# A change to a kernel

A Trainium2 kernel in Tile. Each change is traced through the code before it is run; then its result is given, and at the end why.

## The inputs

From the reference program:

~~~python
D_MODEL = 1024
BATCH = 1
SEQ = 128
DEPTH = 2
DEC_BATCH = 1
DEC_SEQ = 512
PAST_LEN = 128
GRID_W = 64
W_A = D_MODEL // 2
N_POOL_GROUPS = 4
POOL_GROUP = W_A // N_POOL_GROUPS
POOL_HALF = (1, 2, 4, 8)
N_HEADS_B = 8
HEAD_DIM_B = (D_MODEL // 2) // N_HEADS_B
W_B = N_HEADS_B * HEAD_DIM_B
WIN_H = 8
WIN_W = 16
W_C = D_MODEL // 2
W_D = D_MODEL // 2
CONV_C = 3
CONV_D = 31
N_EVEN = (DEPTH + 1) // 2
N_ODD = DEPTH // 2
IN_EVEN = 2 * W_A + 4 * W_B
IN_ODD = 4 * W_C + 3 * W_D
EPS = 1e-6
kernel_name = "hybrid_pool_natten_conv_dit_step"
_drawn_inputs = setup_inputs
def setup_inputs(seed: int = 0) -> dict:
    key = jax.random.key(seed)
    ks = jax.random.split(key, 24)
    nrm = lambda k, s: jax.random.normal(k, s, jnp.float32)
    D = D_MODEL
    return {
        "x_prompt": nrm(ks[0], (BATCH, SEQ, D)),
        "x_sample": nrm(ks[1], (DEC_BATCH, DEC_SEQ, D)),
        "cache_k": nrm(ks[2], (DEC_BATCH, N_EVEN, N_HEADS_B, PAST_LEN, HEAD_DIM_B)),
        "cache_v": nrm(ks[3], (DEC_BATCH, N_EVEN, N_HEADS_B, PAST_LEN, HEAD_DIM_B)),
        "c": nrm(ks[4], (DEC_BATCH, D)),
        "c_ctx": nrm(ks[5], (D,)),
        "norm_g": 1.0 + 0.02 * nrm(ks[6], (DEPTH, D)),
        "w_mod": 0.5 * D ** -0.5 * nrm(ks[7], (DEPTH, D, 3 * D)),
        "b_mod": 0.02 * nrm(ks[8], (DEPTH, 3 * D)),
        "w_in_even": D ** -0.5 * nrm(ks[9], (N_EVEN, D, IN_EVEN)),
        "w_pool": POOL_GROUP ** -0.5 * nrm(ks[10], (N_EVEN, N_POOL_GROUPS, POOL_GROUP, POOL_GROUP)),
        "pool_scale": 1.0 + 0.1 * nrm(ks[11], (N_EVEN, W_A)),
        "rpb": 0.1 * nrm(ks[12], (N_EVEN, N_HEADS_B, 2 * WIN_H - 1, 2 * WIN_W - 1)),
        "w_out_even": (W_A + W_B) ** -0.5 * nrm(ks[13], (N_EVEN, W_A + W_B, D)),
        "w_in_odd": D ** -0.5 * nrm(ks[14], (N_ODD, D, IN_ODD)),
        "conv_c": CONV_C ** -0.5 * nrm(ks[15], (N_ODD, CONV_C, W_C)),
        "conv_d": CONV_D ** -0.5 * nrm(ks[16], (N_ODD, CONV_D, W_D)),
        "conv_d_b": 0.02 * nrm(ks[17], (N_ODD, W_D)),
        "ln_g": 1.0 + 0.02 * nrm(ks[18], (N_ODD, W_D)),
        "ln_b": 0.02 * nrm(ks[19], (N_ODD, W_D)),
        "w_out_odd": (W_C + W_D) ** -0.5 * nrm(ks[20], (N_ODD, W_C + W_D, D)),
        "final_g": 1.0 + 0.02 * nrm(ks[21], (D,)),
    }
def setup_inputs(seed=0):
    import zlib
    import numpy as np
    out = dict(_drawn_inputs(seed))
    spreads = {}
    factors = {'cache_k': 6.021,
     'cache_v': 5.076,
     'norm_g': 2.86,
     'pool_scale': 3.759,
     'rpb': 64.0,
     'conv_d_b': 26.039,
     'ln_g': 64.0,
     'ln_b': 64.0,
     'final_g': 7.36}
    for name, (base, spread) in spreads.items():
        noise = np.random.default_rng([zlib.crc32(name.encode()), seed]).standard_normal(out[name].shape)
        drawn = base * np.exp(spread * noise) if base else spread * noise
        out[name] = __import__('jax').numpy.asarray(drawn.astype(out[name].dtype))
    for name, factor in factors.items():
        out[name] = (out[name] * factor).astype(out[name].dtype)
    return out
~~~

## The kernel

This version passes the check below. Parts that the changes do not touch are left out, as marked.

~~~python
from contextlib import ExitStack
from functools import partial
import numpy as np
import concourse.bacc as bacc
import concourse.bass as bass
import concourse.tile as tile
from concourse import mybir
from concourse.bass_utils import run_bass_kernel_spmd
from concourse.masks import make_identity
F32 = mybir.dt.float32
F32R = mybir.dt.float32r
BF16 = mybir.dt.bfloat16
AF = mybir.ActivationFunctionType
ALU = mybir.AluOpType
ET = mybir.EngineType
AX = mybir.AxisListType
P = 128
D = 1024
NK = 8
TP = 128
TS = 512
T = TP + TS
H0 = 384
# ... lines 24 to 31 stand in the diff
HD = 64
EPS = 1e-6
# ... lines 34 to 39 stand in the diff
SMALL = [
    ("norm_g", 2 * NK), ("b_mod", 2 * 3 * NK), ("pool_scale", 4), ("conv_c", 4 * 3),
    ("conv_d", 4 * 31), ("conv_d_b", 4), ("ln_g", 4), ("ln_b", 4), ("final_g", NK), ("mask_i", 32), ("mask_e", 2),
]
OFF = {}
_o = 0
for _n, _s in SMALL:
    OFF[_n] = (_o, _o + _s)
    _o += _s
NSMALL = _o
def build(nc, tc, ctx, a):
    V, S, G, PE = nc.vector, nc.scalar, nc.gpsimd, nc.tensor
    PS = bass.MemoryType.PSUM
    const = ctx.enter_context(tc.tile_pool(name="const", bufs=1))
    hpool = ctx.enter_context(tc.tile_pool(name="hpool", bufs=1))
    opool = ctx.enter_context(tc.tile_pool(name="opool", bufs=16))
    wpool = ctx.enter_context(tc.tile_pool(name="wpool", bufs=4))
    cond = const.tile([P, 2 * NK], F32, name="cond")
    small = const.tile([P, NSMALL], F32, name="small")
    def sm(name):
        lo, hi = OFF[name]
        return small[:, lo:hi]
    def view(t, off, dims):
        return bass.AP(tensor=t.tensor, offset=t.offset + off, ap=[list(t.ap[0])] + [list(d) for d in dims])
    def two(t, n):
        return t.rearrange("p (a b) -> p a b", b=n)
    conds = const.tile([P, NK, 32], F32, name="conds")
    G.memset(conds, 0.0)
    eps = const.tile([P, 1], F32, name="eps")
    G.memset(eps, EPS)
    eps2 = const.tile([P, 1], F32, name="eps2")
    ones = const.tile([P, P], F32, name="ones")
    G.memset(ones, 1.0 / D)
    warm = ones.bitcast(BF16)
    sel = const.tile([P, 4, P], F32, name="sel")
    G.memset(sel, 0.0)
    for g in range(4):
        G.memset(sel[32 * g:32 * g + 1, g, :], 1.0)
# ... lines 78 to 80 left out
    G.tensor_tensor(view(fold, 0, [[2, 2], [1, 2]]), view(ident, 0, [[32, 2], [1, 2]]), view(ident, 64, [[32, 2], [1, 2]]),
                    op=ALU.add)
    mod = [const.tile([P, 3, NK, 2], F32, name=f"mod{l}") for l in range(2)]
# ... lines 84 to 86 left out
    def behind(op, prev):
        tc.add_manual_dep(op.ins, prev.ins.name,
                          mybir.DependencyInfo(mybir.DependencyClass.NoSync, mybir.DependencyReason.DATA), reason="order")
    pins = []
    roots = []
    def split(hi, lo, src):
        op = S.copy(hi, src)
        for prev in pins:
            behind(op, prev)
        V.tensor_tensor(lo, src, hi.bitcast(F32), op=ALU.subtract)
    def dma_w(src, eng=S):
        raw = wpool.tile([P, D], F32, name="w_raw", bufs=2)
        eng.dma_start(raw, src)
        return raw
    def split_w(raw):
        hi = wpool.tile([P, D], F32R, name="w_hi")
        lo = wpool.tile([P, D], F32R, name="w_lo")
        split(hi, lo, raw)
        return hi, lo
    order = [a["w_in_even"][m] for m in (4, 0, 5, 1, 6, 2, 7, 3)]
    order += [a["w_v"][:, k * D:(k + 1) * D] for k in range(4)]
    order += [a["w_in_even"][m + i] for i in range(4) for m in (8, 12)] + [a["w_in_even"][23]]
    order += [a["w_out_even"][m] for m in range(NK)]
    order += [a["w_in_odd"][m] for m in (20, 16, 21, 17, 22, 18, 23, 19)]
# ... lines 111 to 120 stand in the diff
        live.append(ready.pop(0))
        if more:
            ahead()
        return live[-1]
    def ahead_behind(op):
        pins.append(op)
        ahead()
        pins.clear()
    def mm_k(ps, w, x_hi, x_lo, k, first, last, hs_=(0, 1)):
        hi, lo = w
        ks = slice(k * P, (k + 1) * P)
        trips = ((hi, x_hi), (hi, x_lo), (lo, x_hi))
        for i, (ww, xx) in enumerate(trips):
            for hf in hs_:
                t0, t1 = HALVES[hf]
                PE.matmul(ps[:, PB + t0:PB + t1], ww[:, ks], xx[k][:, t0:t1],
                          start=(first and i == 0), stop=(last and i == 2))
    def mtile(pool, x_hi, x_lo, more=True):
        w = next_w(len(live), more)
        ps = pool.tile([P, 1024], F32, name="mm")
# ... lines 141 to 143 left out
    def full(ps):
        return ps[:, PB:PB + T]
    def ps_sample(ps):
        return view(ps, PB, [[384, 2], [1, 256]])
    def ps_prompt(ps):
        return ps[:, PB + 256:PB + 384]
    def tok_sample(t):
        return view(t, 0, [[384, 2], [1, 256]])
    SEGS = ((0, slice(256, 384)), (1, None))
    def seg_view(t, seg):
        return tok_sample(t) if seg is None else t[:, seg]
    def stat_add(stat, acc, n, on, first, last):
        w = n // 4
        for g in range(4):
            PE.matmul(stat[32 * g:32 * g + 32, 0:w], on[:, 0:32], acc[:, g * w:(g + 1) * w], start=first, stop=last,
                      tile_position=(0, 32 * g))
    def rsqrt_bcast(stat, rs, bc, n, scale=1.0):
        w = n // 4
        roots.append(S.activation(rs[:, 0:w], stat[:, 0:w], AF.Sqrt, bias=eps, scale=scale))
        op = V.reciprocal(rs[:, 0:w], rs[:, 0:w])
        for g in range(4):
            PE.matmul(bc(g, w), sel[:, g, :], rs[:, 0:w], start=True, stop=True)
        return op
    bm = [sm("b_mod").rearrange("p (l j k) -> p l j k", l=2, j=3)[:, l] for l in range(2)]
    ng = [sm("norm_g").rearrange("p (l k) -> p l k", l=2)[:, l] for l in range(2)]
    def mod_scale(l, k0, n):
        V.scalar_tensor_tensor(hs[l][:, k0:k0 + n, :], mod[l][:, 1, k0:k0 + n, :], 1.0,
                               ng[l][:, k0:k0 + n].unsqueeze(2).broadcast_to([P, n, 2]), op0=ALU.add, op1=ALU.mult)
    def make_h(l, k, xr, tmp):
        h = tmp.tile([P, T], F32, name="h32")
        for c, seg in SEGS:
            S.activation(seg_view(h, seg), seg_view(xr, seg), AF.Identity, bias=mod[l][:, 0, k, c:c + 1],
                         scale=hs[l][:, k, c:c + 1])
        S.copy(h_hi[k], h)
        return h
    w_in = a["w_in_even"]
    gb = [None] * 4
    ga = [None] * 4
    def silu_gb(ps, name):
        t = opool.tile([P, T], F32, name=name, tag="o")
        S.activation(t, full(ps), AF.Silu)
        return t
    def natural(t, mh):
        return view(t, 32 * mh, [[8, 4], [GW, 8], [1, 8]])
    def grouped(ps, mh):
        return view(ps, PB + 384 * mh, [[64, 4], [8, 8], [1, 8]])
    def silu_ga(ps, name):
        t = opool.tile([P, T], F32, name=name, tag="o")
        for mh in range(2):
            S.activation(natural(t, mh), grouped(ps, mh), AF.Silu)
        S.activation(t[:, TS:T], ps_prompt(ps), AF.Silu)
        return t
    modc = ExitStack()
    modp = modc.enter_context(tc.tile_pool(name="modp", bufs=2, side="right"))
# ... lines 198 to 203 stand in the diff
        if len(wts) < len(todo):
            wt = modp.tile([P, D], F32, name="wt")
            nc.sync.dma_start(wt, a["w_modT"][todo[len(wts)]])
            wts.append(wt)
    def fill_mod(n):
        for _ in range(min(n, len(todo))):
            dma_wt()
# ... lines 211 to 218 stand in the diff
                if j == 1:
                    mod_scale(l, 0, NK)
    pmm = ctx.enter_context(tc.tile_pool(name="pmm", bufs=2, space=PS))
    with ExitStack() as st:
        sp = st.enter_context(tc.tile_pool(name="start", bufs=1))
        tmp = st.enter_context(tc.tile_pool(name="starttmp", bufs=2))
        pp = st.enter_context(tc.tile_pool(name="startps", bufs=1, space=PS))
        st.enter_context(tc.manual_schedule(engines={ET.PE, ET.Activation, ET.DVE, ET.SP}))
        wm_f = a["w_mod"]
        def load_mod(d, n=2):
            for j in range(n):
                t = tmp.tile([P, NK, P], F32, name="wm", bufs=11)
                nc.sync.dma_start(t.rearrange("p k n -> p (k n)"), wm_f[len(wms) % 2, d])
                wms.append(t)
# ... lines 233 to 241 left out
        raws.append(dma_w(w_in[21], nc.sync))
# ... lines 243 to 246 left out
        def keep_warm(n):
            for _ in range(n):
                PE.matmul(bc[:, 0:256], warm[:, 0:P], warm, start=True, stop=True)
        S.activation(conds[:, :, 0:2], two(cond, 2), AF.Silu)
        S.activation(eps2, conds[:, 0, 2:3], AF.Sqrt, bias=eps)
# ... lines 252 to 260 left out
        bc2 = two(bc, 512)[:, :, 0:320]
        S.activation(rs, mtr[:, 0:160], AF.Sqrt, bias=eps)
        V.reciprocal(rs, rs)
        keep_warm(6)
        def mod_rows(d):
            acc = macc()
            for k in range(NK):
                for j in range(2):
                    g = 2 * (k % 2) + j
                    PE.matmul(acc[32 * g:32 * g + 32, 0:P], conds[:, k, :], wms[2 * d + j][:, k, :],
# ... lines 271 to 274 left out
        def mod_fin(d, rows):
            PE.matmul(mtr[:, 384:388], rows, fold, start=True, stop=True)
            V.tensor_tensor(mod[0][:, 0:2, d, :], two(mtr[:, 384:388], 2),
                            bm[0][:, 0:2, d].unsqueeze(2).broadcast_to([P, 2, 2]), op=ALU.add)
            mod_scale(0, d, 1)
        def xr(k):
            V.tensor_tensor(two(xk[k], 320), two(xk[k], 320), bc2 if k < 2 else two(r0, 320), op=ALU.mult)
# ... lines 282 to 284 left out
        def lo(k):
            V.tensor_tensor(h_lo[k], h32[k], h_hi[k].bitcast(F32), op=ALU.subtract)
        def warm_up(n):
            for _ in range(n):
                PE.matmul(mtr[:, 160:288], warm[:, 0:P], warm[:, 0:P], start=True, stop=True)
        rows = mod_rows(0)
        for g in range(4):
            PE.matmul(bc[:, (g // 2) * 512 + (g % 2) * 160:(g // 2) * 512 + (g % 2 + 1) * 160], sel[:, g, :], rs,
# ... lines 293 to 295 left out
        first = [split_w(raws[0])]
        load_mod(2, 1)
        raws.append(dma_w(w_in[22], nc.sync))
# ... lines 299 to 301 left out
        fps = [pmm.tile([P, 1024], F32, name="mm") for _ in range(2)]
# ... lines 303 to 313 left out
        first.append(split_w(raws[1]))
# ... lines 315 to 319 left out
        S.copy(two(r0, 320), bc2)
        fps.append(pp.tile([P, 1024], F32, name="mm"))
# ... lines 322 to 325 left out
        first.append(split_w(raws[2]))
# ... lines 327 to 331 left out
        cb = a["condb"]
        nc.sync.dma_start(condb, bass.AP(tensor=cb.tensor, offset=cb.offset, ap=[[0, P], [1, 2 * D]]))
        dma_wt()
        raws.append(dma_w(order.pop(0), nc.sync))
# ... lines 336 to 342 left out
        for k in range(2, NK):
# ... lines 344 to 347 left out
            if k == NK - 2:
                ready.append(split_w(raws[3]))
# ... lines 350 to 353 left out
            if k == 4:
                S.activation(condb, condb, AF.Silu)
# ... lines 356 to 358 left out
        for i in range(3):
            gb[i] = silu_gb(fps[i], f"gb{i}")
    attc = ExitStack()
    att = attc.enter_context(tc.tile_pool(name="att", bufs=2))
    ctxv = att.tile([P, 512], F32, name="ctxv", bufs=1)
    vt = att.tile([P, 5, 512], F32, name="vt", bufs=1)
    NB = 2
    bias = [att.tile([P, 1280], F32, name=f"bias{j}", bufs=1) for j in range(NB)]
    mps = ExitStack()
    ps_s = mps.enter_context(tc.tile_pool(name="ps_s", bufs=2, space=PS))
    ps_t = mps.enter_context(tc.tile_pool(name="ps_t", bufs=1, space=PS))
    ps_o = mps.enter_context(tc.tile_pool(name="ps_o", bufs=1, space=PS))
    mixc = ExitStack()
    mix = mixc.enter_context(tc.tile_pool(name="mix", bufs=2))
    rf = a["rpb"]
    for j in range(NB):
# ... lines 375 to 407 stand in the diff
    nc.sync.dma_start(wp, a["w_pool"])
    def pool_mixer(g):
        half = (1, 2, 4, 8)[g]
        u = mix.tile([P, UW], F32, name="u", bufs=1)
        inv = mix.tile([P, T], F32, name="inv", bufs=1)
        iv = a["inv"][g]
        nc.sync.dma_start(inv, bass.AP(tensor=iv.tensor, offset=iv.offset, ap=[[0, P], [1, T]]))
        for z in (slice(0, U0), slice(U0 + TS, U1), slice(U1 + TP, UW)):
            G.memset(u[:, z], 0.0)
        ps = mtile(pmm, h_hi, h_lo, False)
        for mh in range(2):
            S.copy(natural(u[:, U0:U0 + TS], mh), grouped(ps, mh))
        op = S.copy(u[:, U1:U1 + TP], ps_prompt(ps))
        ahead_behind(op)
        cur, w = u, 1
        while w < 2 * half:
            nx = mix.tile([P, UW], F32, name="ub", bufs=2)
            V.tensor_tensor(nx[:, 0:UW - 2 * w + 1], cur[:, 0:UW - 2 * w + 1], cur[:, w:UW - w + 1], op=ALU.add)
            cur, w = nx, 2 * w
        p = mix.tile([P, T], F32, name="pp")
        for j, (c, seg) in enumerate(SEGS):
            o, n = ((U1, TP), (U0, TS))[j]
            pv, ivv = seg_view(p, seg), seg_view(inv, seg)
            wsum, uu = cur[:, o - half:o - half + n], u[:, o:o + n]
            if seg is None:
                wsum, uu = two(wsum, 256), two(uu, 256)
            V.tensor_tensor(pv, wsum, ivv, op=ALU.mult)
            V.tensor_tensor(pv, pv, uu, op=ALU.subtract)
        return p
    def pool_out(g, p):
        ps = pmm.tile([P, 1024], F32, name="mm")
        for t0, t1 in HALVES:
            PE.matmul(ps[:, PB + t0:PB + t1], wp[:, g, :], p[:, t0:t1], start=True, stop=True)
        ao = mix.tile([P, T], F32, name="ao", bufs=1)
        sc = sm("pool_scale")[:, g:g + 1]
        V.scalar_tensor_tensor(tok_sample(ao), ps_sample(ps), sc, two(ga[g][:, 0:TS], 256), op0=ALU.mult, op1=ALU.mult)
        V.scalar_tensor_tensor(ao[:, 256:384], ps_prompt(ps), sc, ga[g][:, TS:T], op0=ALU.mult, op1=ALU.mult)
        hi = opool.tile([P, T], F32R, name="o_hi", tag="o")
        lo = opool.tile([P, T], F32R, name="o_lo", tag="o")
        split(hi, lo, ao)
        o_hi[g], o_lo[g] = hi, lo
    o_hi = [None] * NK
    o_lo = [None] * NK
    fill_mod(FILL_P[0])
    pend = None
    for g in range(4):
        ga[g] = silu_ga(mtile(pmm, h_hi, h_lo), f"ga{g}")
        fill_mod(FILL_P[1 + 2 * g])
        p = pool_mixer(g)
# ... lines 457 to 462 stand in the diff
    vps.append(pmm.tile([P, 1024], F32, name="mm")[:, 0:512])
    vsl = [slice(0, 128), slice(128, 256), slice(384, 512), slice(512, 640), slice(256, 384)]
    for k2 in range(4):
        fill_mod(FILL_V[k2])
        hi, lo = next_w(len(live))
        for k in (2 * k2, 2 * k2 + 1):
            whi, wlo = (t[:, (k % 2) * 512:(k % 2) * 512 + 512] for t in (hi, lo))
            for c in range(5):
                for n, (xx, ww) in enumerate(((h_hi, whi), (h_hi, wlo), (h_lo, whi))):
                    PE.matmul(vps[c], xx[k][:, vsl[c]], ww, start=(k == 0 and n == 0), stop=(k == NK - 1 and n == 2))
        if k2 == 1:
            pool_out(*pend)
    for c in range(5):
        S.copy(vt[:, c, :], vps[c])
    nc.sync.dma_start(a["out_v"], vt[:, 4, :])
    nc.sync.dma_start(ctxv, a["cache_v"])
# ... lines 479 to 537 stand in the diff
        sume = atp.tile([P, 2], F32, name="sume2")
        sn = atp.tile([P, 256], F32, name="snp", bufs=1)
        s2 = two(sn, P)
        spp = [ps_s.tile([P, 512], F32, name="ps_s") for _ in range(2)]
        for hh in range(2):
            PE.matmul(spp[hh][:, 0:P], c["q32"][HR[hh]], c["k32"][HR[hh]], start=True, stop=True)
            V.tensor_reduce(mx[:, hh:hh + 1], spp[hh][:, 0:P], axis=AX.X, op=ALU.max)
        V.tensor_scalar(mx, mx, -1.0, None, op0=ALU.mult)
        for hh in range(2):
            S.activation(s2[:, hh, :], spp[hh][:, 0:P], AF.Exp, bias=mx[:, hh:hh + 1], scale=1.0,
                         accum_out=sume[:, hh:hh + 1])
        rc = atp.tile([P, 2], F32, name="rc2")
        V.reciprocal(rc, sume)
        V.tensor_tensor(s2, s2, rc.unsqueeze(2).broadcast_to([P, 2, P]), op=ALU.mult)
        c["snp"] = sn
    def flip(pool, sn, n, name="pt"):
# ... lines 554 to 560 stand in the diff
        c = st_[i]
        if b == 0:
            c["po"] = ps_o.tile([P, 512], F32, name="ps_o")
        keys = ((0, 1, -1), (1, -1, 2), (-1, 2, 3), (0, -1, 3))[b]
        for n, k in enumerate(keys):
            for hh in range(2):
                h = 2 * i + hh
                vv = (ctxv if k < 0 else vt[:, k, :])[:, h * HD:(h + 1) * HD]
                PE.matmul(c["po"][HR[hh], b * P:(b + 1) * P], vv, c["pts"][b][hh][:, n * P:(n + 1) * P],
                          start=(n == 0), stop=(n == 2))
    def values_prompt(i):
        c = st_[i]
        pop = ps_s.tile([P, 512], F32, name="ps_s")
        for hh in range(2):
            h = 2 * i + hh
            PE.matmul(pop[HR[hh], 0:P], vt[:, 4, h * HD:(h + 1) * HD], c["ptp"][:, hh * P:(hh + 1) * P], start=True,
                      stop=True)
        popc = atp.tile([P, P], F32, name="popc", bufs=1)
        S.copy(popc, pop[:, 0:P])
        c["popc"] = popc
    def gate_b(i):
        c = st_[i]
        po = c["po"]
        bo = atp.tile([P, T], F32, name="bo", bufs=1)
        V.tensor_tensor(bo[:, 256:384], c["popc"], gb[i][:, 256:384], op=ALU.mult)
        for rh in range(2):
            r0_ = 32 * rh
            for m0 in (1, 4):
                V.tensor_tensor(view(bo, 384 * rh + 8 * m0, [[8, 3], [GW, 4], [1, 8]]),
                                view(po, 64 * (m0 - 1) + r0_, [[64, 3], [8, 4], [1, 8]]),
                                view(gb[i], 64 * m0 + (128 if m0 > 3 else 0) + r0_, [[64, 3], [8, 4], [1, 8]]), op=ALU.mult)
            V.tensor_tensor(view(bo, 384 * rh, [[56, 2], [GW, 4], [1, 8]]),
                            view(po, 384 + r0_, [[64, 2], [8, 4], [1, 8]]),
                            view(gb[i], r0_, [[576, 2], [8, 4], [1, 8]]), op=ALU.mult)
        hi = opool.tile([P, T], F32R, name="o_hi", tag="o")
        lo = opool.tile([P, T], F32R, name="o_lo", tag="o")
        split(hi, lo, bo)
        o_hi[4 + i], o_lo[4 + i] = hi, lo
# ... lines 599 to 623 stand in the diff
            if k < NK - 1:
                yield
        gb3_in(ps)
        yield
# ... lines 628 to 687 stand in the diff
    lp = ctx.enter_context(tc.tile_pool(name="lp", bufs=2))
    pl3 = ctx.enter_context(tc.tile_pool(name="pl3", bufs=1, space=PS))
    pst = ctx.enter_context(tc.tile_pool(name="pst", bufs=1, space=PS))
    class Rot:
        n = 1
        def tile(self, *args, **kw):
            self.n += 1
            return (pl3 if self.n % 3 == 2 else pmm).tile(*args, **kw)
    pl = Rot()
    x2 = [lp.tile([P, T], F32, name=f"x2_{k}", bufs=1) for k in range(NK)]
    def reload_x(m):
# ... lines 699 to 702 left out
    def finish(l, m, ps, res, hs_):
        g = mod[l][:, 2, m, :]
        out = x2[m]
        if len(hs_) == 2:
            segs = ((0, ps_prompt(ps), out[:, 256:384], res[:, 256:384]),
                    (1, ps_sample(ps), tok_sample(out), tok_sample(res)))
        elif hs_[0] == 0:
            segs = tuple((c, ps[:, PB + a0:PB + a1], out[:, a0:a1], res[:, a0:a1]) for c, a0, a1 in ((0, 256, 384), (1, 0, 256)))
        else:
            segs = ((1, ps[:, PB + H0:PB + T], out[:, H0:T], res[:, H0:T]),)
        for c, p_, o_, r_ in segs:
            V.scalar_tensor_tensor(o_, p_, g[:, c:c + 1], r_, op0=ALU.mult, op1=ALU.add)
# ... lines 715 to 719 left out
        if m == NK - 1:
            return sq, V.tensor_tensor(sq, out[:, t0:t1], out[:, t0:t1], op=ALU.mult)
        S.activation(sq, out[:, t0:t1], AF.Square)
        V.tensor_tensor(accs[:, t0:t1], accs[:, t0:t1], sq, op=ALU.add)
# ... lines 724 to 728 left out
        return bc[:, 0:t1 - t0], op
    NG = 3
    def out_proj(l, res_of, emit):
        if not early:
            live.clear()
            ws = [next_w() for _ in range(3)]
            early.extend(pl.tile([P, 1024], F32, name="mm") for _ in ws)
            for ks in (range(4), range(4, NK)):
                for w, ps in zip(ws, early):
                    for k in ks:
                        mm_k(ps, w, o_hi, o_lo, k, k == 0, k == NK - 1)
# ... lines 740 to 746 stand in the diff
        res = [res_of(m) for m in ms]
        pss = [pl.tile([P, 1024], F32, name="mm") for _ in ms]
        later = []
        for hf, (t0, t1) in enumerate(HALVES):
            for n, m in enumerate(ms):
                if m == NK - 1:
                    for step in later[:-2]:
                        step()
                    later = later[-2:]
                for k in range(NK):
                    mm_k(pss[n], ws[n], o_hi, o_lo, k, k == 0, k == NK - 1, (hf,))
# ... lines 758 to 761 left out
            if l == 1 and hf == 1:
                spare = pl.tile([P, 1024], F32, name="mm")
                for _ in range(18):
                    PE.matmul(spare[:, 0:128], warm[:, 0:P], warm[:, 0:P], start=True, stop=True)
# ... lines 766 to 769 left out
            if later:
                with tc.issue_after(op.ins):
                    later.pop(0)()
            bc, op = norm_half(hf, stat, sq, bc)
            if later:
                with tc.issue_after(op.ins):
                    for step in later:
                        step()
            if l == 1 and hf == 0:
                later = emit(0, bc)
            else:
                for step in emit(hf, bc):
                    step()
    def emit_h(hf, bc):
        t0, t1 = HALVES[hf]
        def step(k):
            xr = lp.tile([P, H0], F32, name="xr2")
            segs = ((1, 0, 256), (0, 256, 384)) if hf == 0 else ((1, H0, T),)
            for c, a0, a1 in segs:
                b0, b1 = a0 - t0, a1 - t0
                V.scalar_tensor_tensor(xr[:, b0:b1], x2[k][:, a0:a1], hs[1][:, k, c:c + 1], bc[:, b0:b1],
                                       op0=ALU.mult, op1=ALU.mult)
            for c, a0, a1 in segs:
                S.activation(h_hi[k][:, a0:a1], xr[:, a0 - t0:a1 - t0], AF.Identity, bias=mod[1][:, 0, k, c:c + 1])
            for c, a0, a1 in segs:
                V.scalar_tensor_tensor(h_lo[k][:, a0:a1], xr[:, a0 - t0:a1 - t0], mod[1][:, 0, k, c:c + 1],
                                       h_hi[k][:, a0:a1].bitcast(F32), op0=ALU.add, op1=ALU.subtract)
        return [partial(step, k) for k in range(NK)]
# ... lines 798 to 800 left out
    fill_mod(99)
    modc.close()
    lq = ctx.enter_context(tc.tile_pool(name="lq", bufs=2))
    gl = [lq.tile([P, GWD], F32, name=f"gl{i}", bufs=1) for i in range(4)]
    G1 = PADC + TS + PADC
    for i in range(4):
        for z in (slice(0, PADC), slice(PADC + TS, G1), slice(G1 + TP, GWD)):
            G.memset(gl[i][:, z], 0.0)
    def glu(i, psb, psa):
        sg = lq.tile([P, T], F32, name="sg", tag="tmp")
        sig = S.activation(sg, full(psb), AF.Sigmoid)
        V.tensor_tensor(two(gl[i][:, PADC:PADC + TS], 256), ps_sample(psa), tok_sample(sg), op=ALU.mult)
        V.tensor_tensor(gl[i][:, G1:G1 + TP], ps_prompt(psa), sg[:, 256:384], op=ALU.mult)
        return sig
    lead = (20, 16, 21)
    live.clear()
    ws = [next_w() for _ in lead]
    lps = [pl.tile([P, 1024], F32, name="mm") for _ in lead]
# ... lines 819 to 823 left out
    pins.append(glu(0, lps[0], lps[1]))
    ps = mtile(pl, h_hi, h_lo)
    pins.clear()
# ... lines 827 to 830 left out
    cc = sm("conv_c").rearrange("p (i w) -> p i w", w=3)
# ... lines 832 to 838 left out
    CW = 1 + TS + 1 + TP + 1
    for i in range(4):
        psc = mtile(pl, h_hi, h_lo)
        cs = lq.tile([P, T], F32, name="cs", tag="tmp")
        S.copy(cs, full(psc))
        pc = lq.tile([P, CW], F32, name="pc", bufs=1)
        for z in (0, TS + 1, CW - 1):
            G.memset(pc[:, z:z + 1], 0.0)
        psx = mtile(pl, h_hi, h_lo)
        V.tensor_tensor(two(pc[:, 1:1 + TS], 256), ps_sample(psx), tok_sample(cs), op=ALU.mult)
        V.tensor_tensor(pc[:, 2 + TS:2 + T], ps_prompt(psx), cs[:, 256:384], op=ALU.mult)
        c3 = lq.tile([P, CW - 2], F32, name="c3", bufs=1)
        S.activation(c3, pc[:, 0:CW - 2], AF.Copy, scale=cc[:, i, 0:1])
        for w in (1, 2):
            V.scalar_tensor_tensor(c3, pc[:, w:w + CW - 2], cc[:, i, w:w + 1], c3, op0=ALU.mult, op1=ALU.add)
        psg = mtile(pl, h_hi, h_lo)
        sgc = lq.tile([P, T], F32, name="sgc", tag="tmp")
        S.activation(sgc, full(psg), AF.Silu)
        psb = mtile(pl, h_hi, h_lo)
        co = lq.tile([P, T], F32, name="co", tag="tmp")
        V.tensor_tensor(co, full(psb), sgc, op=ALU.mult)
        V.tensor_tensor(tok_sample(co), tok_sample(co), two(c3[:, 0:TS], 256), op=ALU.mult)
        V.tensor_tensor(co[:, 256:384], co[:, 256:384], c3[:, TS + 1:T + 1], op=ALU.mult)
        put_o(i, co)
    def gate_d(i):
        psg = mtile(pl, h_hi, h_lo)
        gd[i] = opool.tile([P, T], F32, name="gd", tag="o")
        S.activation(gd[i], full(psg), AF.Silu)
    for i in range(3):
        gate_d(i)
    cd = sm("conv_d").rearrange("p (i w) -> p i w", w=31)
    cv = []
    for i in range(4):
        z = lp.tile([P, TG], F32, name="cv", tag=f"cv{i}", bufs=1)
        V.tensor_scalar(z, gl[i][:, 0:TG], cd[:, i, 0:1], sm("conv_d_b")[:, i:i + 1], op0=ALU.mult, op1=ALU.add)
        for w in range(1, 31):
            V.scalar_tensor_tensor(z, gl[i][:, w:w + TG], cd[:, i, w:w + 1], z, op0=ALU.mult, op1=ALU.add)
        cv.append(z)
    GH = ((0, TG // 2), (TG // 2, TG))
    def total(name, parts):
        acc = lq.tile([P, TG], F32, name="lnacc", bufs=1)
        V.tensor_tensor(acc, parts[0], parts[1], op=ALU.add)
        V.tensor_tensor(acc, acc, parts[2], op=ALU.add)
        V.tensor_tensor(acc, acc, parts[3], op=ALU.add)
# ... lines 883 to 885 left out
    for t0, t1 in GH:
        ps = pst.tile([P, 512], F32, name="bc")
        PE.matmul(ps[:, 0:t1 - t0], ones, mu[:, t0:t1], start=True, stop=True)
        for i in range(4):
            V.scalar_tensor_tensor(cv[i][:, t0:t1], ps[:, 0:t1 - t0], -2.0, cv[i][:, t0:t1], op0=ALU.mult, op1=ALU.add)
# ... lines 891 to 893 left out
    for t0, t1 in GH:
# ... lines 895 to 899 left out
        for i in range(4):
            V.tensor_tensor(cv[i][:, t0:t1], cv[i][:, t0:t1], bc[:, 0:t1 - t0], op=ALU.mult)
    for i in range(4):
        zd = lq.tile([P, TG], F32, name="zd", tag="tmp")
        S.activation(zd, cv[i], AF.Silu, bias=sm("ln_b")[:, i:i + 1], scale=sm("ln_g")[:, i:i + 1])
        do = lq.tile([P, T], F32, name="do", tag="tmp")
        V.tensor_tensor(tok_sample(do), two(zd[:, 0:TS], 256), tok_sample(gd[i]), op=ALU.mult)
        V.tensor_tensor(do[:, 256:384], zd[:, TS + PADC:TS + PADC + TP], gd[i][:, 256:384], op=ALU.mult)
        put_o(4 + i, do)
    def emit_y(hf, bc):
        t0, t1 = HALVES[hf]
        n = t1 - t0
        if hf == 0:
            ys = [lq.tile([P, 2, H0], F32, name="y", bufs=4) for _ in range(4)]
        else:
            ys = [two(lq.tile([P, GWD], F32, name="y1", tag=f"gl{i}", bufs=1)[:, 0:2 * n], n) for i in range(4)]
        def step(m):
            y = ys[m // 2]
            V.scalar_tensor_tensor(y[:, m % 2, 0:n], x2[m][:, t0:t1], sm("final_g")[:, m:m + 1], bc,
                                   op0=ALU.mult, op1=ALU.mult)
# ... lines 920 to 923 left out
        return [partial(step, m) for m in range(NK)]
# ... lines 925 to 930 left out
def kernel(x_prompt, x_sample, cache_k, cache_v, c, c_ctx, norm_g, w_mod, b_mod, w_in_even, w_pool, pool_scale,
           rpb, w_out_even, w_in_odd, conv_c, conv_d, conv_d_b, ln_g, ln_b, w_out_odd, final_g):
    A = {k: np.asarray(v) for k, v in locals().items()}
# ... lines 934 to 949 left out
    arr["condb"] = np.ascontiguousarray(np.stack([A["c_ctx"], A["c"].reshape(-1)]))
# ... lines 951 to 954 left out
    flip = A["rpb"][0][:, ::-1, ::-1].reshape(NH, RB)
    z = np.zeros((NH, 32), f)
    arr["rpb"] = np.ascontiguousarray(np.concatenate([z, flip, np.zeros((NH, RBW - 32 - RB), f)], axis=1))
    arr["w_pool"] = np.ascontiguousarray(A["w_pool"][0].transpose(1, 0, 2))
    inv = np.zeros((4, T), f)
    for g, half in enumerate((1, 2, 4, 8)):
        cnt = []
        for t in (TS, TP):
            pos = np.arange(t)
            cnt.append(1.0 / (np.clip(pos + half, 0, t) - np.clip(pos - half, 0, t)))
# ... lines 965 to 968 left out
    mask_i = np.where((j >= cl) & (j < cl + 16), 0.0, NEG).astype(f)
    mask_e = np.where(np.arange(P)[:, None] // 64 == np.arange(2)[None, :], 0.0, NEG).astype(f)
    small = {
# ... lines 972 to 976 left out
        "ln_b": vec(A["ln_b"].reshape(-1)), "final_g": vec(A["final_g"]), "mask_i": mask_i, "mask_e": mask_e,
    }
    arr["small"] = np.ascontiguousarray(np.concatenate([small[n] for n, _ in SMALL], axis=1))
# ... lines 980 to 984 left out
    for n, s in (("y", (P, NK, T)), ("k", (4, P, TP)), ("v", (P, 512))):
# ... lines 986 to 992 left out
    k = r["out_k"].reshape(NH, HD, TP).transpose(0, 2, 1)
    v = r["out_v"].reshape(TP, NH, HD).transpose(1, 0, 2)
    return (yp[None], ys[None], np.ascontiguousarray(k)[None, None], np.ascontiguousarray(v)[None, None])
~~~

## The check

Each version is built for the chip and then run in the instruction-level simulator with its race detector on. The run must end, and the outputs must be finite and agree with the reference within bounds. A version can fail by a data race, a semaphore race, a deadlock, NaN or inf, wrong values, a read of memory that it has not written, or a refusal by the build. The simulator fills memory that was never written with NaN and refuses most reads of bytes that still belong to an earlier tile. Tile gives a tile its slot at its first write; tiles of one tag take their slots in the order in which the code first writes them, while other ready work may be reordered; a deadlock over slots is found when the kernel is built.

## Change 1, to the kernel above

~~~diff
--- before.py
+++ after.py
@@ -24,8 +24,7 @@
 PB = 128
 HALVES = ((0, H0), (H0, T))
 AHEAD = 2
-FILL = ((1, 1, 2), (2, 0, 1), (1, 1, 1), (1, 2, 2))
-FILL_P, FILL_V, FILL_O = (2, 1, 1, 1, 1, 1, 0, 1, 0), (2, 2, 2, 2), (2, 2, 2, 2, 2, 2, 2)
+FILL_P, FILL_V, FILL_O = (2, 1, 1, 1, 1, 1, 0, 1, 0), (2, 2, 2, 2), (1, 1, 1)
 GW = 64
 ROWS = 8
 NH = 8
@@ -34,6 +33,8 @@
 NEG = -1e30
 RB = 15 * 31
 RBW = 576
+STEPS = ((1, 2, 1), (1, 2, 1), (1, 2, 1), (1, 2, 1)) + ((1, 2, 1), (1, 2, 1), (1, 2, 1), (1, 1, 1)) * 2
+STEPS += ((1, 1, 1), (1, 1, 0), (1, 1, 0), (1, 1, 1))
 PADC = 15
 TG = TP + PADC + TS + 1
 UPAD = 8
@@ -111,10 +112,13 @@
     order += [a["w_in_odd"][m + i] for i in range(4) for m in (4, 8, 12, 0)]
     order += [a["w_in_odd"][m] for m in range(24, 28)]
     order += [a["w_out_odd"][m] for m in range(NK)]
-    ready, live = [], []
+    ready, live, pre = [], [], []
+    def prefetch():
+        while order and len(pre) < 2:
+            pre.append(dma_w(order.pop(0), nc.sync))
     def ahead():
-        while order and len(live) + len(ready) < 4 and len(ready) < AHEAD:
-            ready.append(split_w(dma_w(order.pop(0))))
+        while (order or pre) and len(live) + len(ready) < 4 and len(ready) < AHEAD:
+            ready.append(split_w(pre.pop(0) if pre else dma_w(order.pop(0))))
     def next_w(free=0, more=True):
         del live[:free]
         ahead()
@@ -198,6 +202,7 @@
     condb = modp.tile([P, 2, D], F32, name="condb", bufs=1)
     junk = modp.tile([P, D], BF16, name="junk", bufs=1)
     wts = []
+    by_hand = []
     todo = [(0, 2, d) for d in range(NK)] + [(1, j, d) for j in (1, 0, 2) for d in range(NK)]
     done = {}
     def dma_wt():
@@ -211,8 +216,10 @@
             l, j, d = todo.pop(0)
             wt = wts.pop(0)
             for c in range(2):
-                tc.keep_in_program_order(V.scalar_tensor_tensor(
-                    junk, wt, 1.0, condb[:, c, :], op0=ALU.mult, op1=ALU.mult, accum_out=mod[l][:, j, d, c:c + 1]))
+                op = V.scalar_tensor_tensor(junk, wt, 1.0, condb[:, c, :], op0=ALU.mult, op1=ALU.mult,
+                                            accum_out=mod[l][:, j, d, c:c + 1])
+                if not by_hand:
+                    tc.keep_in_program_order(op)
             if d == NK - 1:
                 m = mod[l][:, j]
                 V.tensor_tensor(m, m, bm[l][:, j].unsqueeze(2).broadcast_to([P, NK, 2]), op=ALU.add)
@@ -375,33 +382,28 @@
         G.memset(bias[j][:, 0:128], 0.0)
         G.memset(bias[j][:, 384:512], 0.0)
         G.memset(view(bias[j], 640, [[384, 2], [1, 128]]), 0.0)
-    def load_raw(half):
-        t = att.tile([P, 4, 256], F32, name="raw_b", bufs=1)
+    raw_b = []
+    def load_raw(i):
+        t = att.tile([P, 2, 256], F32, name="raw_b", bufs=1)
         for r in range(8):
             for m in range(2):
                 p0 = 64 * m + 8 * r
                 nc.sync.dma_start(t[p0:p0 + 8], bass.AP(
-                    tensor=rf.tensor, offset=rf.offset + 4 * half * RBW + 31 * r + 8 * m + 24,
-                    ap=[[1, 8], [RBW, 4], [1, 256]]))
-        return t
-    raws_b = [load_raw(0)]
-    def raw_of(i, j):
-        return raws_b[-1][:, 2 * (i % 2) + j, :]
+                    tensor=rf.tensor, offset=rf.offset + 2 * i * RBW + 31 * r + 8 * m + 24,
+                    ap=[[1, 8], [RBW, 2], [1, 256]]))
+        raw_b[:] = [t]
     bs = [[t[:, 128:512], t[:, 512:896], t[:, 0:384], t[:, 896:1280]] for t in bias]
-    def bias_inner(i):
-        if i == 2:
-            raws_b.append(load_raw(1))
-        for j, t in enumerate(bias):
-            ab = t[:, 128:384]
-            G.tensor_tensor(view(ab, 0, [[64, 4], [8, 8], [1, 8]]), view(raw_of(i, j), 248, [[-8, 4], [-31, 8], [-1, 8]]),
-                            view(sm("mask_i"), 0, [[8, 4], [0, 8], [1, 8]]), op=ALU.add)
-            G.tensor_copy(view(t, 512, [[256, 2], [1, 128]]), two(ab, 128))
-    def bias_edge(i):
-        for j, t in enumerate(bias):
-            for s in range(2):
-                G.tensor_scalar(view(t, 896 + 256 * s, [[64, 2], [8, 8], [1, 8]]),
-                                view(raw_of(i, j), 240, [[-8, 2], [-31, 8], [-1, 8]]), sm("mask_e")[:, s:s + 1], None,
-                                op0=ALU.add)
+    def bias_inner(j):
+        t = bias[j]
+        ab = t[:, 128:384]
+        G.tensor_tensor(view(ab, 0, [[64, 4], [8, 8], [1, 8]]), view(raw_b[0][:, j, :], 248, [[-8, 4], [-31, 8], [-1, 8]]),
+                        view(sm("mask_i"), 0, [[8, 4], [0, 8], [1, 8]]), op=ALU.add)
+        G.tensor_copy(view(t, 512, [[256, 2], [1, 128]]), two(ab, 128))
+    def bias_edge(j):
+        for s in range(2):
+            G.tensor_scalar(view(bias[j], 896 + 256 * s, [[64, 2], [8, 8], [1, 8]]),
+                            view(raw_b[0][:, j, :], 240, [[-8, 2], [-31, 8], [-1, 8]]), sm("mask_e")[:, s:s + 1], None,
+                            op0=ALU.add)
     UW = UPAD + TS + UPAD + TP + UPAD
     U0, U1 = UPAD, UPAD + TS + UPAD
     wp = mix.tile([P, 4, P], F32, name="wp", bufs=1)
@@ -457,6 +459,8 @@
         if pend:
             pool_out(*pend)
         pend = (g, p)
+        if g == 1:
+            load_raw(0)
         fill_mod(FILL_P[2 + 2 * g])
     vps = [ps_s.tile([P, 512], F32, name="ps_s") for _ in range(2)]
     vps += [ps_t.tile([P, 512], F32, name="ps_t"), ps_o.tile([P, 512], F32, name="ps_o")]
@@ -479,59 +483,70 @@
     mixc.close()
     atc = ExitStack()
     atp = atc.enter_context(tc.tile_pool(name="atp", bufs=2))
-    def k_in(i, ps):
-        kh = atp.tile([P, 2, T], F32R, name="kh", bufs=1)
-        kl = atp.tile([P, 2, T], F32R, name="kl", bufs=1)
-        k32 = atp.tile([P, TP], F32, name="k32", bufs=1)
+    HR = (slice(0, 64), slice(64, 128))
+    st_ = [{} for _ in range(4)]
+    kl = atp.tile([P, 2, T], F32R, name="kl", bufs=1)
+    for hh in range(2):
+        G.memset(kl[HR[1 - hh], hh, :].bitcast(F32), 0.0)
+    def ctx_in(i):
         cs = atp.tile([P, 2, P], F32, name="ctxk", bufs=1)
         nc.sync.dma_start(cs, a["cache_k"][:, i])
-        S.copy(kh[:, :, 256:384], cs)
-        V.tensor_tensor(kl[:, :, 256:384], cs, kh[:, :, 256:384].bitcast(F32), op=ALU.subtract)
+        st_[i]["cs"] = cs
+    def k_in(i, ps):
+        kh = atp.tile([P, 2, T], F32R, name="kh")
+        k32 = atp.tile([P, TP], F32, name="k32", bufs=1)
         for hh in range(2):
             hr, ot = HR[hh], HR[1 - hh]
             S.copy(tok_sample(kh[hr, hh, :]), ps_sample(ps[hr]))
             nc.sync.dma_start(tok_sample(kh[ot, hh, :]).bitcast(F32), tok_sample(kh[hr, hh, :]).bitcast(F32))
+        S.copy(kh[:, :, 256:384], st_[i]["cs"])
+        S.copy(k32, ps_prompt(ps))
+        nc.sync.dma_start(a["out_k"][i], k32)
+        st_[i].update(kh=kh, kps=ps, k32=k32)
+    def k_lo(i):
+        kh, ps, cs = (st_[i][n] for n in ("kh", "kps", "cs"))
+        for hh in range(2):
+            hr = HR[hh]
             V.tensor_tensor(tok_sample(kl[hr, hh, :]), ps_sample(ps[hr]), tok_sample(kh[hr, hh, :]).bitcast(F32),
                             op=ALU.subtract)
-            nc.sync.dma_start(tok_sample(kl[ot, hh, :]).bitcast(F32), tok_sample(kl[hr, hh, :]).bitcast(F32))
-        S.copy(k32, ps_prompt(ps))
-        nc.sync.dma_start(a["out_k"][i], k32)
-        st_[i].update(kh=kh, kl=kl, k32=k32)
+        for hh in range(2):
+            hr = HR[hh]
+            V.tensor_tensor(kl[hr, hh, 256:384], cs[hr, hh], kh[hr, hh, 256:384].bitcast(F32), op=ALU.subtract)
     def q_in(i, ps):
         qq = atp.tile([P, 2, TS], F32R, name="qq")
-        q32 = atp.tile([P, TP], F32, name="q32", bufs=1)
-        for hh in range(2):
-            hr, ot = HR[hh], HR[1 - hh]
-            for o, off, step, n in ((0, 64, 320, 192), (384, 0, 576, 64)):
-                src = view(ps[hr], PB + off, [[step, 2], [1, n]])
-                qs = slice(o, o + 2 * n)
-                S.activation(two(qq[hr, hh, qs], n), src, AF.Copy, scale=0.125)
-                V.scalar_tensor_tensor(two(qq[ot, hh, qs], n), src, 0.125, two(qq[hr, hh, qs].bitcast(F32), n),
-                                       op0=ALU.mult, op1=ALU.subtract)
+        q32 = atp.tile([P, TP], F32, name="q32")
+        pieces = [(hh, slice(o, o + 2 * n), view(ps[HR[hh]], PB + off, [[step, 2], [1, n]]), n)
+                  for hh in range(2) for o, off, step, n in ((0, 64, 320, 192), (384, 0, 576, 64))]
+        for hh, qs, src, n in pieces:
+            S.activation(two(qq[HR[hh], hh, qs], n), src, AF.Copy, scale=0.125)
         S.activation(q32, ps_prompt(ps), AF.Copy, scale=0.125)
+        for hh, qs, src, n in pieces:
+            V.scalar_tensor_tensor(two(qq[HR[1 - hh], hh, qs], n), src, 0.125, two(qq[HR[hh], hh, qs].bitcast(F32), n),
+                                   op0=ALU.mult, op1=ALU.subtract)
         st_[i].update(qq=qq, q32=q32, pts={}, sns={})
-    HR = (slice(0, 64), slice(64, 128))
-    st_ = [{} for _ in range(4)]
-    def softmax(i, b, hh, sps):
-        sn = atp.tile([P, 384], F32, name="sn", bufs=4)
-        mx = atp.tile([P, 1], F32, name="mx")
-        V.tensor_tensor_reduce(out=sn, in0=sps[:, 0:384], in1=bs[hh][b], scale=-1.0, scalar=3e38,
-                               op0=ALU.add, op1=ALU.min, accum_out=mx)
-        sume = atp.tile([P, 1], F32, name="sume")
-        S.activation(sn, sn, AF.Exp, bias=mx, scale=-1.0, accum_out=sume)
-        rc = atp.tile([P, 1], F32, name="rc")
-        V.reciprocal(rc, sume)
-        V.tensor_scalar(sn, sn, rc, None, op0=ALU.mult)
-        return sn
     def scores(i, b):
         c = st_[i]
         sps = [ps_s.tile([P, 512], F32, name="ps_s") for _ in range(2)]
         for hh in range(2):
             qv = c["qq"][:, hh, 128 * b:128 * b + 128]
-            for n, kk in enumerate((c["kh"], c["kl"])):
+            for n, kk in enumerate((c["kh"], kl)):
                 km = kk[:, hh, 128 * b:128 * b + 384] if b < 3 else view(kk[:, hh, :], 0, [[256, 3], [1, 128]])
                 PE.matmul(sps[hh][:, 0:384], qv, km, start=(n == 0), stop=(n == 1))
-        c["sns"][b] = [softmax(i, b, hh, sps[hh]) for hh in range(2)]
+        sns = []
+        for hh in range(2):
+            sn = atp.tile([P, 384], F32, name="sn", bufs=4)
+            mx = atp.tile([P, 1], F32, name="mx", bufs=4)
+            V.tensor_tensor_reduce(out=sn, in0=sps[hh][:, 0:384], in1=bs[hh][b], scale=-1.0, scalar=3e38,
+                                   op0=ALU.add, op1=ALU.min, accum_out=mx)
+            sume = atp.tile([P, 1], F32, name="sume", bufs=4)
+            S.activation(sn, sn, AF.Exp, bias=mx, scale=-1.0, accum_out=sume)
+            sns.append((sn, sume))
+        c["sns"][b] = sns
+    def norm(i, b):
+        for sn, sume in st_[i]["sns"][b]:
+            rc = atp.tile([P, 1], F32, name="rc", bufs=4)
+            V.reciprocal(rc, sume)
+            G.tensor_scalar(sn, sn, rc, None, op0=ALU.mult)
     def prompt_scores(i):
         c = st_[i]
         mx = atp.tile([P, 2], F32, name="mx2")
@@ -554,7 +569,7 @@
         tps = pool.tile([P, 512], F32, name=pool.name)
         for k in range(n):
             PE.transpose(tps[:, k * P:(k + 1) * P], sn[:, k * P:(k + 1) * P], ident)
-        pt = atp.tile([P, n * P], F32, name=name, bufs=3 if n == 3 else 1)
+        pt = atp.tile([P, n * P], F32, name=name, bufs=2 if n == 3 else 1)
         S.copy(pt, tps[:, 0:n * P])
         return pt
     def values(i, b):
@@ -599,25 +614,24 @@
     def gb3_in(ps):
         gb[3] = opool.tile([P, T], F32, name="gb3", tag="o")
         S.copy(gb[3], full(ps))
-        tc.keep_in_program_order(S.activation(gb[3], gb[3], AF.Silu))
+        S.activation(gb[3], gb[3], AF.Silu)
     early = []
-    k_ready = []
     def stream():
         for i in range(4):
             for take in (q_in, k_in):
                 w = next_w(len(live))
+                prefetch()
+                if take is k_in:
+                    ctx_in(i)
                 ps = pmm.tile([P, 1024], F32, name="mm")
                 for k in range(NK):
                     mm_k(ps, w, h_hi, h_lo, k, k == 0, k == NK - 1)
                     if k < NK - 1:
                         yield
-                if take is k_in:
-                    k_ready.append(partial(k_in, i, ps))
-                else:
-                    take(i, ps)
+                take(i, ps)
                 yield
-            fill_mod(sum(FILL[i]))
         w = next_w(len(live))
+        prefetch()
         ps = pmm.tile([P, 1024], F32, name="mm")
         for k in range(NK):
             mm_k(ps, w, h_hi, h_lo, k, k == 0, k == NK - 1)
@@ -628,60 +642,73 @@
         live.clear()
         for n in range(2):
             w = next_w(0)
+            prefetch()
             ps = pmm.tile([P, 1024], F32, name="mm")
             early.append((w, ps))
             for k in range(NK - 1):
                 mm_k(ps, w, o_hi, o_lo, k, k == 0, False)
                 yield
-    with tc.manual_schedule(engines={ET.PE}):
+    prefetch()
+    with tc.manual_schedule(engines={ET.PE, ET.Activation, ET.DVE, ET.Pool, ET.SP}):
+        by_hand.append(1)
         work = stream()
         def feed(n):
             for _ in range(n):
                 if next(work, StopIteration) is StopIteration:
                     return
-        def block(n):
-            if n >= 1 and n <= 16:
-                i1, b1 = divmod(n - 1, 4)
-                c1 = st_[i1]
-                if b1 == 0:
-                    c1["ptp"] = flip(ps_s, c1["snp"], 2, "ptp")
-                p0 = flip(ps_t, c1["sns"][b1][0], 3)
-            if n >= 2:
-                i2, b2 = divmod(n - 2, 4)
-                if b2 == 0:
-                    values_prompt(i2)
-                values(i2, b2)
-                if b2 == 3:
-                    gate_b(i2)
-            if n >= 1 and n <= 16:
-                c1["pts"][b1] = [p0, flip(ps_t, c1["sns"][b1][1], 3)]
+        def flips(n):
+            i, b = divmod(n, 4)
+            c = st_[i]
+            if b == 1:
+                c["ptp"] = flip(ps_s, c["snp"], 2, "ptp")
+            c["pts"][b] = [flip(pool, sn, 3) for pool, (sn, _) in zip((ps_t, ps_s), c["sns"][b])]
+        def outs(n):
+            i, b = divmod(n, 4)
+            if b == 1:
+                values_prompt(i)
+            values(i, b)
+            if b == 3:
+                gate_b(i)
+        for j in range(2):
+            bias_inner(j)
+            bias_edge(j)
         feed(16)
-        bias_inner(0)
-        bias_edge(0)
-        k_ready.pop()()
-        feed(4)
+        load_raw(1)
+        k_lo(0)
+        feed(6)
         for n in range(16):
             i, b = divmod(n, 4)
-            if b == 0:
+            scores(i, b)
+            if b == 3 and i < 3:
+                k_lo(i + 1)
+            if b == 1:
                 prompt_scores(i)
-            scores(i, b)
-            if b == 2 and i < 3:
-                bias_inner(i + 1)
-            if b == 3 and i < 3:
-                bias_edge(i + 1)
-                k_ready.pop()()
-            feed(2)
-            block(n)
-            feed(2 if n < 13 else 1)
+            feed(STEPS[n][0])
+            norm(i, b)
+            if i < 3 and b == 2:
+                bias_inner(0)
+                bias_inner(1)
+            if i < 3 and b == 3:
+                bias_edge(0)
+                bias_edge(1)
+                if i < 2:
+                    load_raw(i + 2)
+            if n:
+                flips(n - 1)
+            fill_mod(1)
+            feed(STEPS[n][1])
+            if n:
+                outs(n - 1)
+            feed(STEPS[n][2])
         feed(1)
-        block(16)
-        feed(1)
-        block(17)
+        flips(15)
+        feed(2)
+        outs(15)
         feed(99)
         for w, ps in early:
             mm_k(ps, w, o_hi, o_lo, NK - 1, False, True)
         early = [ps for _, ps in early]
-        fill_mod(FILL_O[0] + FILL_O[1])
+    by_hand.clear()
     atc.close()
     attc.close()
     mps.close()
@@ -740,7 +767,8 @@
         for m in range(NK - NG):
             ps = early.pop(0) if early else mtile(pl, o_hi, o_lo)
             finish(l, m, ps, res_of(m), (0, 1))
-            fill_mod(FILL_O[2 + m])
+            if l == 0 and m < len(FILL_O):
+                fill_mod(FILL_O[m])
         ms = list(range(NK - NG, NK))
         live.clear()
         ws = [next_w() for _ in ms]
~~~

### Trace

1. Hunks in order.
 - Constants: `FILL` goes, `FILL_O` becomes `(1, 1, 1)`, `STEPS` (16 triples) is new.
 - `prefetch`/`pre`: weight loads on the SP queue into `w_raw` (2 slots).
 - `by_hand` drops `keep_in_program_order` in `fill_mod`.
 - `raw_b` is `[P, 2, 256]`, one slot, reloaded per head pair; `bias_inner`/`bias_edge` go per `j`; `load_raw(0)` moves to `g == 1`.
 - `kl` becomes one persistent tile with half zeroed; `kh` and `q32` get 2 slots, `pt` drops from 3 to 2; `k_lo` and `norm` are new, and `norm` multiplies on Pool.
 - `flips` uses `ps_t` and `ps_s`.
 - The manual schedule covers PE, Activation, DVE, Pool and SP.
 - `out_proj` calls `fill_mod` only for `l == 0`, `m < 3`.

2. `STEPS` against the stream. Each `take` yields 8 times: `q_in(i)` comes at step 16i+8, `k_in(i)` at 16i+16, `gb3_in` at 72, the first early product is 73-79, the second 80-86. Feeds: 16+6=22 before the loop. Trips 0-3 add 4 each (38), trips 4-11 add 4,4,4,3 twice (68), trips 12-15 add 3,2,2,3 (78), then 1 and 2 (81).

3. Is `k_lo(i + 1)` ever called before `st_[i+1]["kps"]` exists? `k_lo(1)` is in trip 3, with 34 steps done (needs 32). `k_lo(2)` in trip 7: 50 done (needs 48). `k_lo(3)` in trip 11: 65 done (needs 64). One step of slack at the tightest, and the order holds.

4. Early products read `o_hi[0..6]`. `o_hi[6]` comes from `gate_b(2)` in `outs(11)`, trip 12. Step 79 is `feed(1)` after trip 15. `o_hi[7]` is read in the closing `mm_k(ps, w, o_hi, o_lo, NK - 1, False, True)` after `outs(15)`. `gb[3]` at step 72 falls in trip 13, ahead of `gate_b(3)`. No name is read while None.

5. Does holding the K accumulator until `k_lo` starve `pmm` (2 slots)? Tiles alternate q, k, q, k. The tile of k2 starts at step 41 in trip 4 and takes k1's slot; `k_lo(1)` stands in trip 3. k3 starts at step 57 in trip 8; `k_lo(2)` is in trip 7. The first early tile at step 73 (trip 13) follows `k_lo(3)` in trip 11. Each release precedes the reuse in program order.

6. Other single or double slots.
 - `ctxk`: `ctx_in(2)` at step 41 follows `k_lo(1)`; `ctx_in(3)` at 57 follows `k_lo(2)`.
 - `k32`: `k_in(1)` at step 32 (trip 2) follows `prompt_scores(0)` in trip 1; likewise trip 6 after 5, and 10 after 9.
 - `kh`/`qq`: `q_in(2)` at step 40 (trip 4) and `k_in(2)` at 48 (trip 6) reuse pair 0's slots, last read by `scores(0, 3)` in trip 3.
 - `q32`: `q_in(2)` in trip 4, after the read in trip 1.
 - `sn` (4): `scores(n+1)` takes the slots of n-1, and `flips(n-1)` is already emitted in trip n.
 - `pt` (2): `outs(n-1)` reads both before the next `flips`.
 With the dependent instructions all on in-order hand-scheduled queues, every wait points backwards in the program, so no cycle forms.

7. `ps_s` (2): scores take both and the DVE reduce frees them; at b=1 `prompt_scores` takes two and frees them through `Exp`; `flips` then takes at most two (`ptp`, one `pt`), freed by `S.copy`; `values_prompt` takes one. `ps_o` for pair i+1 is first written in `outs(4i+4)`, a trip after `gate_b(i)` in `outs(4i+3)`. `ptp` uses `snp` from trip 4i+1 and is built at trip 4i+2.

8. Does the bias rewrite hit a pending read? `bias_inner` writes columns 128:384, 512:640 and 768:896 at b=2, after `scores(i, 2)` has issued its read of `t[:, 0:384]`; b=3 reads 896:1280, rewritten only by `bias_edge` after `scores(i, 3)`. Tile orders Pool's write behind the DVE reads. Raw contents: `load_raw(1)` follows the first bias calls, pairs 2 and 3 load at i=0 and i=1 after the edges, and `i < 2` stops there. View offset 248-24-217-7=0 stays in the 256 columns.

9. `kl`: the other-half rows are zeroed by `G.memset(kl[HR[1 - hh], hh, :].bitcast(F32), 0.0)`, own-half rows and columns 256:384 by `k_lo`, so all 640 columns of both halves are written. The removed terms are q_lo times k_lo, second order in the rounding; q_lo times k_hi remains through `kh[ot]`, still copied by DMA. The next pair's `k_lo` follows `scores(i, 3)` on PE. Is a float32 memset under a float32r operand refused? The bytes of `kh[ot]` were already written as float32 through a bitcast DMA; the Trainium skill does not say more, so a builder check remains a small risk.

10. Weight ring: `pre` holds at most 2, and a new `w_raw` load is issued only after the tile two back was popped and split. FIFO order through `pre` keeps the order of `order`; the loop condition `order or pre` drains leftovers afterwards. `w_hi`/`w_lo` have 4 slots against live+ready of at most 4.

11. Modulation count: `FILL_P` gives 8, `FILL_V` 8, sixteen `fill_mod(1)` give 16: 32 = `len(todo)`. Everything is ready before `finish`, and `FILL_O` becomes a no-op. The DVE is hand-ordered, so the missing `keep_in_program_order` is replaced.

12. `norm` on Pool: `sn` and `rc` are SBUF, pointer scalar as in `bias_edge`. `gate_b(3)` needs two `opool` slots: 8+6 outputs are alive and `gb[3]` is read before `hi` is written, so 16 suffice.

13. SBUF at the attention peak, bytes per partition. Assuming 16 h tiles: h 40960, `opool` 40960, `wpool` 40960, constants about 5824 (some left out), `modp` 18432, `att` 24576. `atp`: kl 5120, kh 10240, qq 8192, sn 6144, pt 3072, bo 2560, q32/ctxk/snp/ptp 1024 each, k32/popc 512 each, small padded about 576: 41024. Sum about 212736 against about 208 KiB. It fits by a hair, but left-out constants prevent a firm total. The change adds roughly 2 KiB, softened by the cuts to `raw_b` and `pt`.

14. No printed line fails. The riskiest new access is the held K accumulator, closed by `k_lo(i + 1)` standing before the next K tile's first write. The remaining risk is the build: the tight SBUF sum and the memset under float32r. The forecast is a pass.

Verdict before the run: it passes the check (chance of passing: 77 in 100).

### Result

The version passed the check. It also gave the right result on a Trainium2 chip.

## Why change 1 passed

A near version deadlocked:

~~~text
DeadlockException: Deadlock detected!
Tile q32_1841 (needed by I-1846, InstActivation from kernel.py::522) is waiting for a slot of tag 'q32' (without tag= or offset=, a tile's tag is its name) of pool 'atp' (bufs=1); all of that tag's slots are held by q32_1662.
Tile ps_s_1891 (needed by I-1893, InstMatmult from kernel.py::558) is waiting for a slot of tag 'ps_s' (without tag= or offset=, a tile's tag is its name) of pool 'ps_s' (bufs=2); all of that tag's slots are held by ps_s_1872, ps_s_1873.
[cut]
~~~

From that version to this one:

~~~diff
--- before.py
+++ after.py
@@ -515,5 +515,5 @@
     def q_in(i, ps):
         qq = atp.tile([P, 2, TS], F32R, name="qq")
-        q32 = atp.tile([P, TP], F32, name="q32", bufs=1)
+        q32 = atp.tile([P, TP], F32, name="q32")
         pieces = [(hh, slice(o, o + 2 * n), view(ps[HR[hh]], PB + off, [[step, 2], [1, n]]), n)
                   for hh in range(2) for o, off, step, n in ((0, 64, 320, 192), (384, 0, 576, 64))]
~~~

The tightest place is `q32`. 22 stream steps run before the loop, and trip 0 feeds 1+2+1, so `q_in(1)` (step 24) is emitted in trip 0. `prompt_scores(0)`, the last reader of pair 0's `q32`, is emitted in trip 1. Two tiles are therefore alive at once, and `q32 = atp.tile([P, TP], F32, name="q32")` gets two slots from the pool's `bufs=2`.

The near version has `bufs=1`. Its message names the cycle's ends: `q32_1841` (an InstActivation) waits for `q32_1662`, and `ps_s_1891` (an InstMatmult) waits for `ps_s_1872` and `ps_s_1873`. The matmul is likely the one in `prompt_scores(0)` that must read `q32_1662`.

The links between are cut; likely they run so. Step 25, still in trip 0, calls `next_w`. Its `S.copy(hi, src)` sits behind the blocked activation, and DVE's `V.tensor_tensor(lo, ...)` waits for it. The reduces of `scores(0, 1)`, which would free both `ps_s` tiles, come later on DVE.

The rule is from the code and message: under hand order, a slot's last reader must not be emitted after the write that waits for that slot, where that write holds up something the reader waits for (here a `ps_s` slot for its output).

The trace in hindsight. The forecast was right. Step 6 decided it: it takes `q32` with 2 slots and sets `q_in(2)` in trip 4 against the read in trip 1; recounted, step 40 falls in trip 4 (38 to 42), so this holds. It did not name that `q_in(1)` already falls in trip 0, ahead of that read, which is why two slots are needed; step 14 chose the K accumulator as the riskiest instead.

Steps 2 to 8 and 11 recount correctly. Step 13 rested on constants partly left out and step 9 on an unseen builder check; the result settles both doubts, space and the float32 memset, in favour of the version.

To carry over. When a producer is moved onto hand-ordered queues in Tile, place each tile's next write and its old tile's last read by trip number; if the write is emitted first, check that the tag has a second slot.
